# A change to a kernel

A Trainium2 kernel in Tile. Each change is traced through the code before it is run; then its result is given, and at the end why.

## The inputs

From the reference program:

~~~python
D_MODEL = 1024
BATCH = 1
SEQ = 256
DEPTH = 1
CHUNK = 64
EPS = 1e-6
ROPE_THETA = 10000.0
A_HEADS = 8
A_DK = 64
A_DV = 64
CONV_K = 4
B_HEADS = 8
B_KV_HEADS = 2
B_HD = 64
IDX_HEADS = 8
IDX_HD = 64
TOPK_MAX = 256
N_GROUPS = 4
EXPERTS_PER_GROUP = 4
N_EXPERTS = N_GROUPS * EXPERTS_PER_GROUP
TOPK_IN_GROUP = 2
D_EXPERT = 256
A_QK_W = A_HEADS * A_DK
A_V_W = A_HEADS * A_DV
B_Q_W = B_HEADS * B_HD
B_KV_W = B_KV_HEADS * B_HD
CONV_W = 2 * A_QK_W + A_V_W
IN_SPLITS = (
    ("a_q", A_QK_W), ("a_k", A_QK_W), ("a_v", A_V_W), ("a_z", A_V_W),
    ("a_beta", A_HEADS), ("a_alpha", A_HEADS),
    ("b_q", B_Q_W), ("b_k", B_KV_W), ("b_v", B_KV_W),
    ("i_q", IDX_HEADS * IDX_HD), ("i_k", IDX_HD), ("i_w", IDX_HEADS),
    ("gate_a", D_MODEL), ("gate_b", D_MODEL),
)
D_IN = sum(n for _, n in IN_SPLITS)
PLE_DIM = 256
HG_HEADS = 4
HG_DK = 128
HG_DV = 128
HG_KW = HG_HEADS * HG_DK
HG_VW = HG_HEADS * HG_DV
HG_CHUNK = 64
FOX_HEADS = 8
FOX_DH = 64
FOX_BLOCK = 128
def setup_inputs(seed=0):
    out = dict(first_inputs(seed))
    for name, value in second_inputs(seed + 1).items():
        if name != "x":
            out[name + "_2"] = value
    return out
def setup_inputs(seed=0):
    import zlib
    import numpy as np
    out = dict(_drawn_inputs(seed))
    spreads = {}
    factors = {'b_gate': 7.952,
     'a_norm_g': 3.815,
     'norm2_g': 2.89,
     'b_router_expert': 4.98,
     'norm_mix_g_2': 5.257,
     'hg_lb_logits_2': 8.0,
     'hg_onorm_g_2': 8.0,
     'fox_q_norm_g_2': 8.0,
     'fox_k_norm_g_2': 8.0,
     'norm_ffn_g_2': 15.409,
     'norm_ple_g_2': 200.0,
     'w_ple_gate_2': 23.808,
     'p_2': 8.0,
     'w_ple_proj_2': 8.0}
    for name, (base, spread) in spreads.items():
        noise = np.random.default_rng([zlib.crc32(name.encode()), seed]).standard_normal(out[name].shape)
        drawn = base * np.exp(spread * noise) if base else spread * noise
        out[name] = jnp.asarray(drawn.astype(out[name].dtype))
    for name, factor in factors.items():
        out[name] = (out[name] * factor).astype(out[name].dtype)
    return out
~~~

## The kernel

This version passes the check below. Parts that the changes do not touch are left out, as marked.

~~~python
from contextlib import ExitStack
import numpy as np
import concourse.bass as bass
import concourse.tile as tile
from concourse import mybir
from concourse._compat import with_exitstack
F32 = mybir.dt.float32
F32R = mybir.dt.float32r
I32 = mybir.dt.int32
AF = mybir.ActivationFunctionType
ALU = mybir.AluOpType
AX = mybir.AxisListType
PSUM = bass.MemoryType.PSUM
S = 256
D = 1024
EPS = 1e-6
NEG = -1e30
CAP = 64
NE = 16
DFF = 2816
RAW = 1024
NACC = 3
NSM = {"a": 3, "b": 2}
# ... lines 24 to 26 left out
    same = (p[:, None] // 64) == (p[None, :] // 64)
# ... lines 28 to 58 left out
COFF, CST = _constants()
@with_exitstack
def body(ctx, tc, I, out, dbg=None):
    nc = tc.nc
    V, A, G, T, SY = nc.vector, nc.scalar, nc.gpsimd, nc.tensor, nc.sync
    dbg = dbg or {}
    cpool = ctx.enter_context(tc.tile_pool(name="cpool", bufs=1))
    wp = ctx.enter_context(tc.tile_pool(name="wp", bufs=3))
    bp = ctx.enter_context(tc.tile_pool(name="bp", bufs=12))
    sp = ctx.enter_context(tc.tile_pool(name="sp", bufs=6))
    psa = ctx.enter_context(tc.tile_pool(name="psa", bufs=2, space=PSUM))
    pss = ctx.enter_context(tc.tile_pool(name="pss", bufs=2, space=PSUM))
    cnt = [0]
    def nm(s):
        cnt[0] += 1
        return f"{s}{cnt[0]}"
    st = ["a"]
# ... lines 76 to 79 left out
    def b4(shape, dt=F32, n="b"):
        return bp.tile(shape, dt, tag="b4", name=nm(n), bufs=12)
    def a4(shape, dt=F32, n="a"):
        return bp.tile(shape, dt, tag="a4", name=nm(n), bufs=8)
    def sg4(shape, dt=F32, n="sg"):
        return bp.tile(shape, dt, tag="sg", name=nm(n), bufs=4)
    def cv(n="cv"):
        return sp.tile([128, S], F32, tag="cv", name=nm(n), bufs=3)
    def f2(shape, dt=F32, n="f"):
        return sp.tile(shape, dt, tag="f2", name=nm(n), bufs=2)
    def b2(shape, dt=F32, n="c"):
        return sp.tile(shape, dt, tag="b2" + st[0], name=nm(n), bufs=NB2[st[0]])
    def b1(shape, dt=F32, n="d"):
        return sp.tile(shape, dt, tag="b1" + st[0], name=nm(n), bufs=NB1[st[0]])
    def tiny(shape, dt=F32, n="t"):
        n_el = int(np.prod(shape[1:]))
        if n_el > 64:
            return sp.tile(shape, dt, tag="t128", name=nm(n), bufs=4)
        tag, bufs = ("t16", N16) if n_el <= 16 else ("t64", N64)
        return sp.tile(shape, dt, tag=tag + st[0], name=nm(n), bufs=bufs[st[0]])
    def stream(name, g):
        old, st[0] = st[0], name
        for v in g:
            if v:
                break
        st[0] = old
    def acc():
        return psa.tile([128, 512], F32, tag="acc", name=nm("acc"), bufs=NACC)
    def sm():
        return pss.tile([128, 512], F32, tag="sm" + st[0], name=nm("sm"), bufs=NSM[st[0]])
    def show(name, ap, sl=None):
        if name in dbg:
            d = dbg[name]
            SY.dma_start(d if sl is None else d[sl], ap)
    def bcast_row(ap, n, off=0):
        return bass.AP(tensor=ap.tensor, offset=ap.offset + off, ap=[[0, 128], [1, n]])
    cst = cpool.tile([128, CST.shape[1]], F32, name="cst")
    def C(k):
        o, n = COFF[k]
        return cst[:, o:o + n]
    ident = C("ident")
    def gain_row(g):
        gb = b4([128, D], n="g")
        SY.dma_start(gb, bcast_row(g, D))
        return gb
# ... lines 125 to 134 left out
        V.tensor_scalar(yi, v.bitcast(I32), 1, None, op0=ALU.logical_shift_right)
# ... lines 136 to 138 left out
        for _ in range(3):
# ... lines 140 to 146 left out
    DE = float(D * EPS)
    def row_scale(ss):
        v = tiny([128, 1])
        V.scalar_tensor_tensor(v, ss[:, 0:1], DE, ss[:, 1:2], op0=ALU.add, op1=ALU.add)
        return scale_diag(rsqrt(v, [128, 1]))
    def scale_diag(y):
        dg = sp.tile([128, 128], F32, tag="dg", name=nm("dg"), bufs=2)
        V.tensor_scalar(dg, ident, y, float(D ** 0.5), op0=ALU.mult, op1=ALU.mult)
        return y, dg
    def gained(x, gb):
        xg, ss = [], []
        for t in range(2):
            o = b4([128, D], n="xg")
            q = tiny([128, 2])
            for hf in range(2):
                half(x[t], gb, o, q, hf)
            xg.append(o)
            ss.append(q)
        return xg, ss
    def half(x, gb, o, q, hf):
        c = slice(hf * 512, (hf + 1) * 512)
        junk = sp.tile([128, 512], F32, tag="junk", name=nm("junk"), bufs=1)
        A.activation(junk, x[:, c], AF.Square, accum_out=q[:, hf:hf + 1])
        V.tensor_tensor(o[:, c], x[:, c], gb[:, c], op=ALU.mult)
    class HT:
        def __init__(self, nb):
            self.h, self.l = [], []
            for j in range(-(-nb // 4)):
                al = a4 if nb > 8 and j < 4 else b4
                self.h.append(al([128, 4, S], F32R, n="hh"))
                self.l.append(al([128, 4, S], F32R, n="hl"))
        def hi(self, k, a=0, b=S):
            return self.h[k // 4][:, k % 4, a:b]
        def lo(self, k, a=0, b=S):
            return self.l[k // 4][:, k % 4, a:b]
    def norm_in(xg, ss):
        return transpose_in(xg, dg=[row_scale(q)[1] for q in ss])
    def split_psum(ps, hi, lo, g=None):
        if g is None:
            A.activation(hi, ps, AF.Copy)
            V.tensor_tensor(lo, ps, hi.bitcast(F32), op=ALU.subtract)
        else:
            A.activation(hi, ps, AF.Copy, scale=g)
            V.scalar_tensor_tensor(lo, ps, g, hi.bitcast(F32), op0=ALU.mult, op1=ALU.subtract)
    def transpose_in(y, nb=8, ht=None, g=None, dg=None):
        ht = ht or HT(nb)
        for t in range(2):
            for j in range(-(-nb // 4)):
                ps = sm()
                n = min(4, nb - 4 * j)
                for k in range(n):
                    src = y[t][:, (4 * j + k) * 128:(4 * j + k + 1) * 128]
                    if dg is None:
                        T.transpose(ps[:, k * 128:(k + 1) * 128], src, ident)
                    else:
                        T.matmul(ps[:, k * 128:(k + 1) * 128], src, dg[t], start=True, stop=True)
                p3 = ps[:, :n * 128].rearrange("p (k t) -> p k t", k=n)
                split_psum(p3, ht.h[j][:, :n, t * 128:(t + 1) * 128], ht.l[j][:, :n, t * 128:(t + 1) * 128], g)
        return ht
    def wraw():
        return wp.tile([128, RAW], F32, tag="raw", name=nm("raw"), bufs=4)
    def wsplit(raw, n):
        hi = wp.tile([128, RAW], F32R, tag="whi", name=nm("whi"), bufs=4)
        A.activation(hi[:, :n], raw[:, :n], AF.Copy)
        lo = wp.tile([128, RAW], F32R, tag="wlo", name=nm("wlo"), bufs=4)
        V.tensor_tensor(lo[:, :n], raw[:, :n], hi[:, :n].bitcast(F32), op=ALU.subtract)
        return hi, lo
    def wload(src, a, n):
        raw = wraw()
        SY.dma_start(raw[:, :a * n].rearrange("p (a n) -> p a n", a=a), src)
        hi, lo = wsplit(raw, a * n)
        return (hi[:, :a * n].rearrange("p (a n) -> p a n", a=a),
                lo[:, :a * n].rearrange("p (a n) -> p a n", a=a))
    def kchunks(K, n):
        st = RAW // n
        return [(k0, min(st, K - k0)) for k0 in range(0, K, st)]
    def tm(ht, w, c0, n, emit, stag=False):
        K = w.shape[0] // 128
        ps = [acc(), acc()]
        ch = kchunks(K, n)
        late = ch[-4:] if stag else []
        def load(k0, kn):
            return wload(w[k0 * 128:(k0 + kn) * 128, c0:c0 + n].rearrange("(k p) c -> p k c", p=128), kn, n)
        def mms(t, k0, kn, wh, wl):
            a, b = t * 128, (t + 1) * 128
            for k in range(kn):
                kk = k0 + k
                T.matmul(ps[t][:, :n], ht.hi(kk, a, b), wh[:, k], start=kk == 0, stop=False)
                T.matmul(ps[t][:, :n], ht.hi(kk, a, b), wl[:, k], start=False, stop=False)
                T.matmul(ps[t][:, :n], ht.lo(kk, a, b), wh[:, k], start=False, stop=kk == K - 1)
        for k0, kn in ch[:len(ch) - len(late)]:
            w_ = load(k0, kn)
            for t in range(2):
                mms(t, k0, kn, *w_)
        ws = [load(k0, kn) for k0, kn in late]
        for t in range(2):
            for (k0, kn), w_ in zip(late, ws):
                mms(t, k0, kn, *w_)
            emit(t, ps[t][:, :n])
    def fm(ht, w, c0, nb, emit, gb=2):
        K = w.shape[0] // 128
# ... lines 248 to 266 left out
        A.activation(e, a, AF.Exp, scale=-1.0)
        d = tiny(shape)
        V.tensor_scalar(d, e, 2.0, None, op0=ALU.add)
# ... lines 270 to 272 left out
        V.tensor_tensor(z, e, r, op=ALU.mult)
        z2 = tiny(shape)
        V.tensor_tensor(z2, z, z, op=ALU.mult)
# ... lines 276 to 280 left out
        V.tensor_tensor(q, q, z, op=ALU.mult)
        V.scalar_tensor_tensor(o, x, 0.0, q, op0=ALU.max, op1=ALU.add)
    def to_ht(o, g=None):
        return transpose_in(o, 4, g=g)
    def finish_mix(w, c_gate, bias, hT):
        gates = []
        for br in range(2):
            sg = [sg4([128, 4, S]) for _ in range(2)]
            for hf in range(2):
                def em(f, ps, hf=hf, br=br, sg=sg):
                    blk = hf * 4 + f
                    bb = bias[:, br * 8 + blk:br * 8 + blk + 1] if bias is not None else 0.0
                    A.activation(sg[hf][:, f], ps, AF.Tanh, bias=bb, scale=0.5)
                fm(hT, w, c_gate + br * 1024 + hf * 512, 4, em)
            gates.append(sg)
        return gates
    def merge(gates, mg, hB, wa, wb):
        for hf in range(2):
            def em(f, ps, hf=hf):
                g = gates[1][hf][:, f]
                V.scalar_tensor_tensor(g, g, 1.0, ps, op0=ALU.add, op1=ALU.mult)
# ... lines 302 to 305 left out
        for hf in range(2):
            def em(f, ps, hf=hf):
                m = gates[0][hf][:, f]
                V.scalar_tensor_tensor(m, m, 1.0, ps, op0=ALU.add, op1=ALU.mult)
                V.tensor_tensor(m, m, gates[1][hf][:, f], op=ALU.add)
                A.activation(ht.h[hf][:, f], m, AF.Copy)
                V.tensor_tensor(ht.l[hf][:, f], m, ht.h[hf][:, f].bitcast(F32), op=ALU.subtract)
            fm(hA, wa, hf * 512, 4, em)
        yield ht
    def out_proj(ht, w, x, gb, scale):
        xg = [b4([128, D], n="xg") for _ in range(2)]
        ss = [tiny([128, 2]) for _ in range(2)]
        for hf in range(2):
            def em(t, ps, hf=hf):
                c = slice(hf * 512, (hf + 1) * 512)
                V.scalar_tensor_tensor(x[t][:, c], ps, scale, x[t][:, c], op0=ALU.mult, op1=ALU.add)
                half(x[t], gb, xg[t], ss[t], hf)
            tm(ht, w, hf * 512, 512, em, stag=hf == 1)
        return xg, ss
    w_in = I["w_in"][0]
    hT = norm_in(*gained(xt, norm1))
    SY.dma_start(cst[:, 128:], I["cst"][:, 128:])
    prow = cpool.tile([76, 128], F32, name="prow")
    G.dma_start(prow[0:16], I["b_gate"][0].rearrange("(r c) -> r c", c=128))
# ... lines 330 to 336 left out
    bct = cpool.tile([128, sum(n for _, n in bcw)], F32, name="bct")
# ... lines 338 to 342 left out
    posi = cpool.tile([128, 2], I["positions"].dtype, name="posi")
    with nc.allow_non_contiguous_dma(reason="256 positions"):
        G.dma_start(posi, I["positions"][0].rearrange("(a p) -> p a", p=128))
    wr20 = cpool.tile([128, 8, 20], F32, name="wr20")
# ... lines 347 to 350 left out
    par = cpool.tile([128, 76], F32, name="par")
    V.tensor_copy(par, parps[:, 0:76])
    hbg = cpool.tile([128, 18], F32, name="hbg")
# ... lines 354 to 369 left out
    def conv(i, dst):
        def em(f, ps):
            zc = sp.tile([128, S + 3], F32, tag="zc", name=nm("zc"), bufs=2)
            G.memset(zc[:, 0:3], 0.0)
            A.activation(zc[:, 3:], ps, AF.Copy)
            y = cv("cy")
            cw = [par[:, 16 + j * 12 + i * 4 + f:17 + j * 12 + i * 4 + f] for j in range(4)]
            A.activation(y, ps, AF.Copy, scale=cw[3])
            for j in (2, 1, 0):
                V.scalar_tensor_tensor(y, zc[:, j:j + S], cw[j], y, op0=ALU.mult, op1=ALU.add)
            th = cv("ct")
            A.activation(th, y, AF.Tanh, scale=0.5)
            V.scalar_tensor_tensor(dst[:, f], th, 1.0, y, op0=ALU.add, op1=ALU.mult)
# ... lines 383 to 385 left out
    def hv(ap):
        return ap.rearrange("p (b q) -> p q b", q=2)
    oA, oeps = [], []
    def delta():
# ... lines 390 to 403 left out
        LT = a4([128, 2, 2, 4, 64], n="LT")
        QK = a4([128, 2, 2, 4, 64], n="QK")
        eG = a4([128, 4, S], n="eG")
        for t in range(2):
            ts_ = slice(t * 128, (t + 1) * 128)
            tk = []
            for src in (qT, kT):
                ps = sm()
                for b in range(4):
                    T.transpose(ps[:, b * 128:(b + 1) * 128], src[:, b, ts_], ident)
                tk.append(ps)
                junk = b2([128, 8, 64], n="sq")
                A.activation(junk.rearrange("p h d -> p (h d)"), ps, AF.Square)
                ss = tiny([128, 8])
                V.tensor_reduce(ss, junk, axis=AX.X, op=ALU.add)
                if src is qT:
                    oe = tiny([128, 8])
                    V.tensor_scalar(oe, ss, 64 * EPS, 256 * EPS * EPS, op0=ALU.mult, op1=ALU.add)
                    oeps.append(oe)
                else:
                    vv = tiny([128, 8])
                    V.tensor_scalar(vv, ss, 4 * EPS, None, op0=ALU.add)
                    r = rsqrt(vv, [128, 8])
                    ri = tiny([128, 8])
                    V.scalar_tensor_tensor(ri, vv, 0.5, r, op0=ALU.mult, op1=ALU.mult)
                    rk.append(r)
                    rki.append(ri)
            yield
            R = b2([128, 2, 4, 64], n="R")
# ... lines 433 to 448 left out
            V.tensor_tensor(k_, tk[1].rearrange("p (b q d) -> p q b d", q=2, d=64),
                            wk[:, :, :, None].to_broadcast([128, 2, 4, 64]), op=ALU.mult)
            kd.append(k_)
            yield
            br = tiny([128, 8])
# ... lines 454 to 478 left out
        V.tensor_tensor(kG, kT, eG, op=ALU.mult)
        V.tensor_tensor(qG, qT, eG, op=ALU.mult)
        def quads(ap, o):
            V.transpose(o, ap)
# ... lines 483 to 504 left out
        DD = a4([128, 2, 8, 64], n="DD")
        DT = a4([128, 2, 8, 64], n="DT")
        for dst, src in ((DT, Ti), (DD, Ti.rearrange("p i j -> p j i"))):
            Z = b2([128, 16, 2, 16], n="Z")
            V.tensor_tensor(Z, src[:, :, None].to_broadcast([128, 16, 2, 16]),
                            xm[:, None, :, None].to_broadcast([128, 16, 2, 16]), op=ALU.mult)
            Y = b2([128, 16, 2, 16], n="Y")
# ... lines 512 to 514 left out
            d4 = dst.rearrange("p t h (x i) -> p (t h) x i", x=4)
            if dst is DT:
                V.tensor_tensor(d4, y1[:, :, None].to_broadcast([128, 16, 4, 16]),
                                mb[:, None, :, None].to_broadcast([128, 16, 4, 16]), op=ALU.mult)
            else:
                for x in range(4):
                    A.activation(d4[:, :, x], y1, AF.Copy, scale=mb[:, x:x + 1])
            yield
        for s in (16, 32):
            for t in range(2):
                lt = LT[:, t].rearrange("p q b i -> p (q b) i")
                def prod(lh, rh):
                    ps = sm()
                    p3 = ps.rearrange("p (h i) -> p h i", h=8)
                    for h in range(8):
                        for c in range(2):
                            r = slice(c * 64, c * 64 + 64)
                            T.matmul(p3[r, h], lh[r, h], rh[r, h], start=True, stop=True)
                    return p3
                px = prod(lt, DD[:, t])
                X = b2([128, 8, 64], n="X")
# ... lines 536 to 543 left out
        for t in range(2):
# ... lines 545 to 548 left out
            V.tensor_tensor(v_, ps.rearrange("p (b q d) -> p q b d", q=2, d=64),
                            hv(rki[t])[:, :, :, None].to_broadcast([128, 2, 4, 64]), op=ALU.mult)
            vs.append(v_)
        St = b1([128, 4, 64], n="St")
        for n in range(4):
# ... lines 554 to 556 left out
            if c == 0:
                ot = b2([128, 2, 4, 64], n="ot")
                oA.append(ot)
            r = b2([128, 2, 4, 64], n="r")
            if n:
# ... lines 562 to 570 left out
                rr = r
            else:
                rr = vs[t]
            p1 = sm()
# ... lines 575 to 580 left out
            if n < 3:
# ... lines 582 to 586 left out
                if n:
                    V.tensor_tensor(St, St, eG[:, :, n * 64 + 63:n * 64 + 64].to_broadcast([128, 4, 64]), op=ALU.mult)
                    V.tensor_tensor(St, St, p5v, op=ALU.add)
                else:
                    V.tensor_copy(St, p5v)
            p2 = sm()
# ... lines 593 to 596 left out
            if n:
                V.tensor_tensor(ot[pc], ot[pc], p24[pc], op=ALU.add)
            else:
                A.activation(ot[pc], p24[pc], AF.Copy)
            yield
# ... lines 602 to 604 left out
    stream("a", dl_)
    zB = [b4([128, 768], n="zB") for _ in range(2)]
    zI = [sg4([128, 584], n="zI") for _ in range(2)]
    def z_group(z, c0, a, b):
        def em(t, ps):
            A.activation(z[t][:, a:b], ps, AF.Copy)
        tm(hT, w_in, c0 + a, b - a, em)
# ... lines 612 to 629 left out
    PI = 3.1415925
    wr = tiny([128, 2, 32])
    def wrap(r):
        V.tensor_scalar(wr, r, PI, -2.0 * np.pi, op0=ALU.is_gt, op1=ALU.mult)
        V.tensor_tensor(r, r, wr, op=ALU.add)
        V.tensor_scalar(r, r, -PI, PI, op0=ALU.max, op1=ALU.min)
# ... lines 636 to 639 left out
    rcos = cpool.tile([128, 2, 2, 32], F32, name="rcos")
    rsin = cpool.tile([128, 2, 2, 32], F32, name="rsin")
# ... lines 642 to 645 left out
    def rope(t, z, nh):
        aa = b4([128, nh, 2, 32], n="ra")
        bb = b4([128, nh, 2, 32], n="rb")
        z4 = z.rearrange("p h (s d) -> p h s d", s=2)
        V.tensor_tensor(aa, z4, rcos[:, t][:, None].to_broadcast([128, nh, 2, 32]), op=ALU.mult)
        for s in range(2):
            G.tensor_tensor(bb[:, :, s], z4[:, :, 1 - s], rsin[:, t, s][:, None].to_broadcast([128, nh, 32]), op=ALU.mult)
        return aa, bb
    oB = []
    def dsa():
        iqT = b4([128, 4, S], n="iqT")
        kk = b2([128, 2, S], n="kk")
        ikT, bkT = kk[:, 0], kk[:, 1]
        iw = []
        for t in range(2):
            z3 = zI[t][:, 0:576].rearrange("p (h d) -> p h d", d=64)
            aa, bb = rope(t, z3, 9)
            io = b4([128, 10, 64], n="io")
            V.tensor_tensor(io[:, 0:9], aa.rearrange("p h s d -> p h (s d)"), bb.rearrange("p h s d -> p h (s d)"), op=ALU.add)
            G.tensor_copy(io[:, 9], io[:, 8])
            w = tiny([128, 8])
            V.tensor_scalar(w, zI[t][:, 576:584], float(8 ** -0.5 * 64 ** -0.5), None, op0=ALU.mult)
            iw.append(w)
            p0, p1 = sm(), sm()
            for k in range(4):
# ... lines 671 to 675 left out
            yield
        bqT = b4([128, 4, S], n="bqT")
        for t in range(2):
            z3 = zB[t][:, 0:640].rearrange("p (h d) -> p h d", d=64)
# ... lines 680 to 696 left out
        for t in (1, 0):
            n = 128 * (t + 1)
            sc = sc2[:, t]
            for b in range(0, 4, 2):
                for par_ in range(2):
# ... lines 702 to 708 left out
                    for bi in range(2):
                        h = 2 * (b + bi) + par_
                        if b == 0 and bi == 0 and par_ == 0:
                            V.tensor_scalar(sc[:, :n], rl[:, bi, :n], iw[t][:, h:h + 1], None, op0=ALU.mult)
                        else:
                            V.scalar_tensor_tensor(sc[:, :n], rl[:, bi, :n], iw[t][:, h:h + 1], sc[:, :n],
                                                   op0=ALU.mult, op1=ALU.add)
# ... lines 716 to 726 left out
        for t in (1, 0):
# ... lines 728 to 731 left out
            for b in range(0, 4, 2):
                for a_ in range(2):
# ... lines 734 to 738 left out
                    L = b2([128, 2, S], n="L")
# ... lines 740 to 766 left out
    stream("b", dsa())
    st[0] = "b"
    hB = to_ht(oB)
    st[0] = "a"
    sz = [f2([128, 512], n="sz") for _ in range(2)]
    def em(t, ps):
        A.activation(sz[t], ps, AF.Tanh, scale=0.5)
        V.scalar_tensor_tensor(sz[t], sz[t], 1.0, ps, op0=ALU.add, op1=ALU.mult)
    tm(hT, w_in, 1536, 512, em)
    gates = finish_mix(w_in, 3416, hbg, hT)
    mg = []
    mm_ = merge(gates, mg, hB, I["w_proj_a"][0], I["w_proj_b"][0])
    next(mm_)
    oAn = []
    for t in range(2):
        ot = oA[t]
        sq = b2([128, 2, 4, 64], n="osq")
        A.activation(sq, ot, AF.Square)
        ss = tiny([128, 2, 4])
        V.tensor_reduce(ss, sq, axis=AX.X, op=ALU.add)
        ve = tiny([128, 2, 4])
        V.scalar_tensor_tensor(ve, ss, 1.0 / 64, hv(oeps[t][0]), op0=ALU.mult, op1=ALU.add)
        r = rsqrt(ve, [128, 2, 4])
        V.tensor_tensor(ot, ot, r[:, :, :, None].to_broadcast([128, 2, 4, 64]), op=ALU.mult)
        on = b2([128, 512], n="on")
        V.tensor_tensor(on.rearrange("p (b q d) -> p q b d", q=2, d=64), ot,
                        sz[t].rearrange("p (b q d) -> p q b d", q=2, d=64), op=ALU.mult)
        oAn.append(on)
        show("o_a", on, slice(t * 128, (t + 1) * 128))
    hA = to_ht(oAn, hbg[:, 16:17])
    mg.append(hA)
    mT = next(mm_)
    xt = [b4([128, D], n="x") for _ in range(2)]
    for t in range(2):
        SY.dma_start(xt[t], I["x"][0, t * 128:(t + 1) * 128, :])
    xg, ss = out_proj(mT, I["w_out"][0], xt, gain_row(I["norm2_g"]), 0.5)
    for t in range(2):
        show("x1", xt[t], slice(t * 128, (t + 1) * 128))
    def up_raw(ex, j, raw=None):
        raw = raw or wraw()
        r4 = raw.rearrange("p (i k f) -> p i k f", i=2, k=2)
        for i, w in enumerate(("w_exp_gate", "w_exp_up")):
            SY.dma_start(r4[:, i], I[w][0, ex].rearrange("(p k) f -> p k f", k=8)[:, 2 * j:2 * j + 2])
        return raw
    def down_raw(ex, k, tile):
        ws = []
        for hf in range(2):
            w = tile()
            SY.dma_start(w, I["w_exp_down"][0, ex, k * 128:(k + 1) * 128, hf * 512:(hf + 1) * 512])
            ws.append(w)
        return ws
    def b2of(name):
        def tile():
            st[0] = name
            w = b2([128, 512], n="wd")
            st[0] = "a"
            return w
        return tile
    first, fdown = {}, {}
    for j in range(4):
        first[0, j] = up_raw(0, j)
    for j in range(4):
        first[1, j] = up_raw(1, j, a4([128, RAW], n="pre"))
    for k in range(2):
        fdown[0, k] = down_raw(0, k, b2of("b"))
    for j in range(4):
        first[2, j] = up_raw(2, j)
    for k in range(2):
        fdown[1, k] = down_raw(1, k, b2of("a"))
    fdown[2, 0] = down_raw(2, 0, b2of("b"))
    fdown[2, 1] = down_raw(2, 1, b2of("a"))
    for j in range(4):
        first[0, j] = wsplit(first[0, j], RAW)
    lg = sm()
    rs_ = [row_scale(q) for q in ss]
    rn = tiny([128, 2])
    for t in range(2):
        V.tensor_scalar(rn[:, t:t + 1], rs_[t][0], float(D ** 0.5), None, op0=ALU.mult)
        for j in range(2):
            ps = sm()
            for k in range(4):
                T.matmul(ps[:, k * 128:(k + 1) * 128], xg[t][:, (4 * j + k) * 128:(4 * j + k + 1) * 128], rs_[t][1],
                         start=True, stop=True)
            hs = b2([128, 4, 128], n="hs")
            A.activation(hs.rearrange("p k t -> p (k t)"), ps, AF.Copy)
            for k in range(4):
                T.matmul(lg[:, t * 20:(t + 1) * 20], hs[:, k], wr20[:, 4 * j + k], start=j == 0 and k == 0, stop=j == 1 and k == 3)
    rl = tiny([128, 2, 20])
    brt = bass.AP(tensor=bco["b_router_group"].tensor, offset=bco["b_router_group"].offset,
                  ap=[bco["b_router_group"].ap[0], [0, 2], [1, 20]])
    V.tensor_tensor(rl, lg[:, 0:40].rearrange("p (t c) -> p t c", t=2), brt, op=ALU.add)
    four = C("four")[:, None].to_broadcast([128, 2, 4])
    def bc4(m):
        return m[:, :, None].to_broadcast([128, 2, 4])
    def top1(x):
        m = tiny([128, 2])
        V.tensor_reduce(m, x, axis=AX.X, op=ALU.max)
        e = tiny([128, 2, 4])
        V.tensor_tensor(e, x, bc4(m), op=ALU.is_equal)
        V.tensor_tensor(e, e, four, op=ALU.mult)
        f = tiny([128, 2])
        V.tensor_reduce(f, e, axis=AX.X, op=ALU.max)
        V.tensor_tensor(e, e, bc4(f), op=ALU.is_equal)
        return m, e
    gm, goh = top1(rl[:, :, 0:4])
    el = tiny([128, 2, 4, 4])
    el4 = rl[:, :, 4:20].rearrange("p t (g e) -> p t g e", g=4)
    for t in range(2):
        V.tensor_tensor(el[:, t], el4[:, t], goh[:, t, :, None].to_broadcast([128, 4, 4]), op=ALU.mult)
    eg = tiny([128, 2, 4])
    V.tensor_reduce(eg, el.rearrange("p t g e -> p t e g"), axis=AX.X, op=ALU.add)
    em_ = tiny([128, 2])
    V.tensor_reduce(em_, eg, axis=AX.X, op=ALU.max)
    V.tensor_tensor(eg, eg, bc4(em_), op=ALU.subtract)
    A.activation(eg, eg, AF.Exp)
    es = tiny([128, 2])
    V.tensor_reduce(es, eg, axis=AX.X, op=ALU.add)
    V.reciprocal(es, es)
    V.tensor_tensor(eg, eg, bc4(es), op=ALU.mult)
# ... lines 886 to 905 left out
    maxi = cpool.tile([128, 1], I32, name="maxi")
    V.tensor_copy(maxi, maxc)
    pos = cpool.tile([128, 2, 16], F32, name="pos")
    V.tensor_copy(pos, pp[:, 0:32].rearrange("p (t e) -> p t e", t=2))
    fits = tiny([128, 2, 16])
    V.tensor_scalar(fits, pos, float(CAP), None, op0=ALU.is_lt)
    psel = cpool.tile([128, 2, 16], F32, name="psel")
    V.scalar_tensor_tensor(psel, pos, 1.0, both, op0=ALU.add, op1=ALU.mult)
    V.tensor_tensor(psel, psel, fits, op=ALU.mult)
    V.tensor_scalar(psel, psel, -1.0, None, op0=ALU.add)
    hnh = [b4([128, 8, 128], F32R, n="hnh") for _ in range(2)]
    hnl = [b4([128, 8, 128], F32R, n="hnl") for _ in range(2)]
    for t in range(2):
        src = xg[t].rearrange("s (p k) -> s k p", k=8)
        A.activation(hnh[t], src, AF.Copy, scale=rn[:, t:t + 1])
        V.scalar_tensor_tensor(hnl[t], src, rn[:, t:t + 1], hnh[t].bitcast(F32), op0=ALU.mult, op1=ALU.subtract)
# ... lines 922 to 925 left out
    V.tensor_reduce(gsum, ge, axis=AX.X, op=ALU.add)
    ggate = tiny([128, 2])
    V.reciprocal(ggate, gsum)
    den = tiny([128, 2])
    V.tensor_tensor(den, p1_, p2_, op=ALU.add)
    V.reciprocal(den, den)
    V.tensor_tensor(den, den, ggate, op=ALU.mult)
    wts = tiny([128, 2, 2])
    V.tensor_tensor(wts[:, 0], p1_, den, op=ALU.mult)
    V.tensor_tensor(wts[:, 1], p2_, den, op=ALU.mult)
    comb = cpool.tile([128, 2, 16], F32, name="comb")
    sid = cpool.tile([128, 2, 2], I32, name="sid")
    wfit = cpool.tile([128, 2, 2], F32, name="wfit")
    slot = tiny([128, 2, 16])
    V.tensor_tensor(slot, pos, C("e64")[:, None].to_broadcast([128, 2, 16]), op=ALU.add)
    V.tensor_tensor(slot, slot, fits, op=ALU.mult)
    tmp = tiny([128, 2, 16])
    sidf = tiny([128, 2, 2])
    fi = tiny([128, 2, 2])
    for i in range(2):
        V.tensor_tensor(tmp, sel[:, i], slot, op=ALU.mult)
        V.tensor_reduce(sidf[:, i], tmp, axis=AX.X, op=ALU.add)
        V.tensor_tensor(tmp, sel[:, i], fits, op=ALU.mult)
        V.tensor_reduce(fi[:, i], tmp, axis=AX.X, op=ALU.add)
    V.tensor_copy(sid, sidf)
    V.tensor_tensor(wfit, wts, fi, op=ALU.mult)
    for i in range(2):
        V.tensor_tensor(tmp, sel[:, i], wts[:, i, :, None].to_broadcast([128, 2, 16]), op=ALU.mult)
        if i:
            V.tensor_tensor(comb, comb, tmp, op=ALU.add)
        else:
            V.tensor_copy(comb, tmp)
    show("comb", comb[:, 0], slice(0, 128))
    show("comb", comb[:, 1], slice(128, 256))
    nof = tiny([128, 2, 16])
    V.tensor_scalar(nof, fits, -1.0, 1.0, op0=ALU.mult, op1=ALU.add)
    V.tensor_tensor(comb, comb, nof, op=ALU.mult)
    most = nc.values_load(maxi[0:1, 0:1], min_val=0, max_val=S)
    with tc.If(most > CAP):
        hxT = [sg4([128, 4, S], n="hxT") for _ in range(2)]
        for t in range(2):
            for j in range(2):
                ps = sm()
                for k in range(4):
                    T.matmul(ps[:, k * 128:(k + 1) * 128], xg[t][:, (4 * j + k) * 128:(4 * j + k + 1) * 128], rs_[t][1],
                             start=True, stop=True)
                V.tensor_copy(hxT[j][:, :, t * 128:(t + 1) * 128], ps.rearrange("p (k t) -> p k t", k=4))
        for ex in range(NE):
            hh = []
            for w in ("w_exp_gate", "w_exp_up"):
                pf = [acc(), acc()]
                for j in range(2):
                    raw = sg4([128, RAW], n="fraw")
                    r3 = raw.rearrange("p (k f) -> p k f", k=4)
                    SY.dma_start(r3, I[w][0, ex, j * 512:(j + 1) * 512, :].rearrange("(k p) f -> p k f", p=128))
                    for f in range(2):
                        for k in range(4):
                            T.matmul(pf[f][:, :S], r3[:, k, f * 128:(f + 1) * 128], hxT[j][:, k],
                                     start=j == 0 and k == 0, stop=j == 1 and k == 3)
                hh.append(pf)
            ax = f2([128, 2, S], n="ax")
            for f in range(2):
                A.activation(ax[:, f], hh[0][f][:, :S], AF.Silu)
                V.tensor_tensor(ax[:, f], ax[:, f], hh[1][f][:, :S], op=ALU.mult)
            rd = []
            for f in range(2):
                raw = sg4([128, RAW], n="fraw")
                SY.dma_start(raw, I["w_exp_down"][0, ex, f * 128:(f + 1) * 128, :])
                rd.append(raw)
            for t in range(2):
                for hf in range(2):
                    c = slice(hf * 512, (hf + 1) * 512)
                    py = acc()
                    for f in range(2):
                        T.matmul(py, ax[:, f, t * 128:(t + 1) * 128], rd[f][:, c], start=f == 0, stop=f == 1)
                    V.scalar_tensor_tensor(xt[t][:, c], py, comb[:, t, ex:ex + 1], xt[t][:, c], op0=ALU.mult, op1=ALU.add)
    ydr = tc.dram_tile([NE * CAP, D], F32, name="ydr")
    xgs = {}
    def gather(g):
        oh = b4([128, 2, 4, 64], F32R, n="oh")
        for t in range(2):
            V.tensor_tensor(oh[:, t], C("iota")[:, None].to_broadcast([128, 4, 64]),
                            psel[:, t, 4 * g:4 * g + 4][:, :, None].to_broadcast([128, 4, 64]), op=ALU.is_equal)
        xg = [a4([128, 2, 4, 2, 64], F32R, n="xg") for _ in range(4)]
        for k in range(8):
            ps = sm()
            p4 = ps.rearrange("p (e i s) -> p e i s", e=4, i=2)
            for i, src in enumerate((hnh, hnl)):
                for t in range(2):
                    T.matmul(p4[:, :, i], src[t][:, k], oh[:, t], start=t == 0, stop=t == 1)
            dst = xg[k // 2][:, k % 2].rearrange("p e i s -> p (e i s)")
            if k % 2:
                V.tensor_copy(dst, ps)
            else:
                A.activation(dst, ps, AF.Copy)
        xgs[g] = xg
    def up(ex):
        g, e = divmod(ex, 4)
        ph = acc()
        for j in range(4):
            hi, lo = first.pop((ex, j), None) if ex == 0 else wsplit(first.pop((ex, j), None) or up_raw(ex, j), RAW)
            for k in range(2):
                for w in (hi, lo):
                    T.matmul(ph, xgs[g][j][:, k, e].rearrange("p i s -> p (i s)"),
                             w.rearrange("p (i k f) -> p i k f", i=2, k=2)[:, :, k],
                             start=j == 0 and k == 0 and w is hi, stop=j == 3 and k == 1 and w is lo)
        return ph
    def act(ph):
        hs = b2([128, 512], n="hs")
        A.activation(hs, ph, AF.Copy)
        pa = sm()
        for b in range(4):
            T.matmul(pa[:, b * 64:(b + 1) * 64], hs[:, b * 128:(b + 1) * 128], C("i64"), start=True, stop=True)
        sl = tiny([128, 128])
        A.activation(sl, pa[:, 0:128], AF.Silu)
        aT = tiny([128, 2, 64])
        V.tensor_tensor(aT.rearrange("p k s -> p (k s)"), sl, pa[:, 128:256], op=ALU.mult)
        return aT
    def down(ex, aT):
        yo = b4([64, D], n="yo")
        pys = [acc(), acc()]
        for k in range(2):
            ws = fdown.pop((ex, k), None)
            if ws is None:
                raw = wraw()
                SY.dma_start(raw, I["w_exp_down"][0, ex, k * 128:(k + 1) * 128, :])
                ws = [raw[:, 0:512], raw[:, 512:1024]]
            for hf in range(2):
                T.matmul(pys[hf][0:64], aT[:, k], ws[hf], start=k == 0, stop=k == 1)
        A.activation(yo[:, 0:512], pys[0][0:64], AF.Copy)
        V.tensor_copy(yo[:, 512:1024], pys[1][0:64])
        SY.dma_start(ydr[ex * CAP:(ex + 1) * CAP, :], yo)
    gather(0)
    prev = None
    for ex in range(NE):
        ph = up(ex)
        if prev is not None:
            down(ex - 1, prev)
        prev = act(ph)
        if ex % 4 == 2 and ex < 12:
            gather(ex // 4 + 1)
    down(NE - 1, prev)
    for t in range(2):
        for i in range(2):
            yg = b4([128, D], n="yg")
            G.indirect_dma_start(out=yg, out_offset=None, in_=ydr,
                                 in_offset=bass.IndirectOffsetOnAxis(ap=sid[:, i, t:t + 1], axis=0))
            V.scalar_tensor_tensor(xt[t], yg, wfit[:, i, t:t + 1], xt[t], op0=ALU.mult, op1=ALU.add)
    for t in range(2):
        show("x2", xt[t], slice(t * 128, (t + 1) * 128))
    w2 = I["w_in_2"][0]
    gf, gm_ = gain_row(I["final_norm_g"]), gain_row(I["norm_mix_g_2"])
    xf, ss = gained(xt, gf)
    xdr = tc.dram_tile([S, D], F32, name="xdr")
    dgs = []
    for t in range(2):
        sg2 = tiny([128, 1])
        xm2 = b4([128, D], n="xm")
        A.activation(xm2, xf[t], AF.Square, accum_out=sg2)
        V.tensor_tensor(xm2, xf[t], gm_, op=ALU.mult)
        v = tiny([128, 2])
        V.scalar_tensor_tensor(v[:, 0:1], ss[t][:, 0:1], DE, ss[t][:, 1:2], op0=ALU.add, op1=ALU.add)
        V.scalar_tensor_tensor(v[:, 1:2], v[:, 0:1], EPS, sg2, op0=ALU.mult, op1=ALU.add)
        y = rsqrt(v, [128, 2])
        dgs.append(scale_diag(y[:, 1:2])[1])
        rf = tiny([128, 1])
        V.tensor_scalar(rf, y[:, 0:1], float(D ** 0.5), None, op0=ALU.mult)
        A.activation(xt[t], xf[t], AF.Copy, scale=rf)
        show("x3", xt[t], slice(t * 128, (t + 1) * 128))
        SY.dma_start(xdr[t * 128:(t + 1) * 128, :], xt[t])
        xf[t] = xm2
    if "stop3" in dbg:
# ... lines 1098 to 1101 left out
    V.tensor_tensor(mx, l0, l1, op=ALU.max)
    e0 = tiny([128, 4])
    e1 = tiny([128, 4])
    V.tensor_tensor(e0, l0, mx, op=ALU.subtract)
    V.tensor_tensor(e1, l1, mx, op=ALU.subtract)
    A.activation(e0, e0, AF.Exp)
    A.activation(e1, e1, AF.Exp)
    V.tensor_tensor(e1, e1, e0, op=ALU.add)
    V.reciprocal(e1, e1)
    V.tensor_tensor(e0, e0, e1, op=ALU.mult)
# ... lines 1112 to 1114 left out
    V.tensor_tensor(lb2, e0, lb1, op=ALU.add)
# ... lines 1116 to 1122 left out
    def em(f, ps):
        th = cv("fth")
        A.activation(th, ps, AF.Tanh, scale=0.5)
        V.tensor_scalar(fg[:, f], th, lb1[:, f:f + 1], lb2[:, f:f + 1], op0=ALU.mult, op1=ALU.add)
        V.tensor_scalar(kT[:, f], th, nlb1[:, f:f + 1], olb2[:, f:f + 1], op0=ALU.mult, op1=ALU.add)
    fm(hT, w2, 512, 4, em)
    def em(f, ps):
        th = cv("qth")
        A.activation(th, ps, AF.Tanh, scale=0.5)
        V.scalar_tensor_tensor(qT[:, f], th, 1.0, ps, op0=ALU.add, op1=ALU.mult)
    fm(hT, w2, 0, 4, em)
    oF, oH = [], []
    def hgrn():
# ... lines 1136 to 1163 left out
        SF = b2([128, 4, 128], n="SF")
        ps = sm()
# ... lines 1166 to 1168 left out
        ST = [b2([128, 4, 128], n="ST") for _ in range(2)]
# ... lines 1170 to 1175 left out
        W = a4([128, 4, S], n="W")
# ... lines 1177 to 1190 left out
        for s in (32, 16, 8, 4, 2, 1):
# ... lines 1192 to 1198 left out
            W = a4([128, 4, S], n="W")
# ... lines 1200 to 1211 left out
        for t in range(2):
# ... lines 1213 to 1225 left out
            V.tensor_tensor(oh_, po.rearrange("p (h d) -> p h d", d=128), r[:, :, None].to_broadcast([128, 4, 128]), op=ALU.mult)
            oH.append(oh_)
            yield
    hl = hgrn()
    stream("a", hl)
    zq = [b4([128, 16, 64], n="zq") for _ in range(2)]
    zv = [b4([128, 520], n="zv") for _ in range(2)]
    for j in range(4):
        def em(t, ps, j=j):
            a, b = j * 386, (j + 1) * 386
            q = zq[t].rearrange("p h d -> p (h d)")
            if b <= 1024:
                A.activation(q[:, a:b], ps, AF.Copy)
            elif a >= 1024:
                A.activation(zv[t][:, a - 1024:b - 1024], ps, AF.Copy)
            else:
                A.activation(q[:, a:1024], ps[:, :1024 - a], AF.Copy)
                A.activation(zv[t][:, 0:b - 1024], ps[:, 1024 - a:], AF.Copy)
        tm(hT, w2, 2048 + j * 386, 386, em)
    hv_ = [b2([128, 512], n="hv") for _ in range(2)]
    def em(t, ps):
        A.activation(hv_[t], ps, AF.Copy)
    tm(hT, w2, 1024, 512, em)
    stream("a", hl)
    def fox():
# ... lines 1251 to 1257 left out
        yield
        fqT = b4([128, 4, S], n="fqT")
        fkT = b4([128, 4, S], n="fkT")
        gq = tiny([128, 1])
        V.tensor_scalar(gq, par[:, 72:73], 0.125, None, op0=ALU.mult)
        for t in range(2):
            sq = b4([128, 16, 64], n="fsq")
            A.activation(sq, zq[t], AF.Square)
            ss = tiny([128, 16])
# ... lines 1267 to 1291 left out
        cdr = tc.dram_tile([8, S], F32, name="cdr")
        SY.dma_start(cdr, cT)
        cr = [b4([128, 4, S], n="cr") for _ in range(2)]
        for i in range(2):
            SY.dma_start(cr[i].rearrange("p h s -> p (h s)"), bcast_row(cdr, 4 * S, off=i * 4 * S))
        c0 = b4([128, 8, 128], n="c0")
        for i in range(2):
            G.tensor_tensor(c0[:, 4 * i:4 * i + 4], cr[i][:, :, 0:128], C("tri")[:, None].to_broadcast([128, 4, 128]), op=ALU.add)
            G.tensor_tensor(cr[i][:, :, 128:256], cr[i][:, :, 128:256], C("tri")[:, None].to_broadcast([128, 4, 128]), op=ALU.add)
        yield
        for t in (1, 0):
# ... lines 1303 to 1306 left out
            for b in range(0, 4, 2):
                for a_ in range(2):
# ... lines 1309 to 1313 left out
                    L = b2([128, 2, S], n="L")
                    for bi in range(2):
                        h = 2 * (b + bi) + a_
                        crow = cr[h // 4][:, h % 4] if t else c0[:, h]
                        V.scalar_tensor_tensor(L[:, bi, :n], pp[:, bi * 256:bi * 256 + n], cc[:, t, h:h + 1], crow,
                                               op0=ALU.add, op1=ALU.subtract)
# ... lines 1320 to 1344 left out
    stream("b", fox())
    st[0] = "b"
    hB = to_ht(oF)
    st[0] = "a"
    hg = [f2([128, 512], n="hg") for _ in range(2)]
    def em(t, ps):
        A.activation(hg[t], ps, AF.Tanh, scale=0.5)
        V.scalar_tensor_tensor(hg[t], hg[t], 1.0, ps, op0=ALU.add, op1=ALU.mult)
# ... lines 1353 to 1362 left out
    hA = to_ht(oH, hbg[:, 17:18])
    mg.append(hA)
    mT = next(mm_)
    x2 = [b4([128, D], n="x") for _ in range(2)]
    for t in range(2):
        SY.dma_start(x2[t], xdr[t * 128:(t + 1) * 128, :])
    xg, ss = out_proj(mT, I["w_out_2"][0], x2, gain_row(I["norm_ffn_g_2"]), 0.5)
    for t in range(2):
        show("x4", x2[t], slice(t * 128, (t + 1) * 128))
    pt_ = [b1([128, 256], n="pt") for _ in range(2)]
    for t in range(2):
        SY.dma_start(pt_[t], I["p_2"][0, 0, t * 128:(t + 1) * 128, :])
    pH = transpose_in(pt_, 2)
    pp_ = [b4([128, D], n="pp") for _ in range(2)]
    for hf in range(2):
        def em(t, ps, hf=hf):
            A.activation(pp_[t][:, hf * 512:(hf + 1) * 512], ps, AF.Copy, scale=0.5)
        tm(pH, I["w_ple_proj_2"][0], hf * 512, 512, em)
    hT = norm_in(xg, ss)
    wg, wu = I["w_ffn_gate_2"][0], I["w_ffn_up_2"][0]
    aT = HT(22)
    for g in range(6):
        nb = 4 if g < 5 else 2
        gs = sg4([128, 4, S], n="gs")
        ac = sg4([128, 4, S], n="ac")
        def em(f, ps):
            A.activation(gs[:, f], ps, AF.Silu)
        fm(hT, wg, g * 512, nb, em)
        def em(f, ps):
            V.tensor_tensor(ac[:, f], gs[:, f], ps, op=ALU.mult)
        fm(hT, wu, g * 512, nb, em)
        A.activation(aT.h[g][:, :nb], ac[:, :nb], AF.Copy)
        V.tensor_tensor(aT.l[g][:, :nb], ac[:, :nb], aT.h[g][:, :nb].bitcast(F32), op=ALU.subtract)
    xg, ss = out_proj(aT, I["w_ffn_down_2"][0], x2, gain_row(I["norm_ple_g_2"]), 1.0)
    for t in range(2):
        show("x5", x2[t], slice(t * 128, (t + 1) * 128))
    hP = norm_in(xg, ss)
    for hf in range(2):
        def em(t, ps, hf=hf):
            c = slice(hf * 512, (hf + 1) * 512)
            th = b2([128, 512], n="th")
            A.activation(th, ps, AF.Tanh, scale=0.5)
            V.scalar_tensor_tensor(th, th, 1.0, pp_[t][:, c], op0=ALU.add, op1=ALU.mult)
            V.tensor_tensor(x2[t][:, c], x2[t][:, c], th, op=ALU.add)
            SY.dma_start(out[0, t * 128:(t + 1) * 128, c], x2[t][:, c])
        tm(hP, I["w_ple_gate_2"][0], hf * 512, 512, em, stag=True)
_INS = ['x', 'positions', 'norm1_g', 'w_in', 'b_gate', 'conv_w', 'a_log', 'dt_bias', 'a_norm_g', 'w_proj_a', 'w_proj_b',
        'w_out', 'norm2_g', 'w_router_group', 'b_router_group', 'w_router_expert', 'b_router_expert', 'w_exp_gate',
        'w_exp_up', 'w_exp_down', 'final_norm_g', 'p_2', 'norm_mix_g_2', 'w_in_2', 'hg_lb_logits_2', 'hg_onorm_g_2',
        'fox_f_bias_2', 'fox_q_norm_g_2', 'fox_k_norm_g_2', 'w_branch_a_2', 'w_branch_b_2', 'w_out_2', 'norm_ffn_g_2',
        'w_ffn_gate_2', 'w_ffn_up_2', 'w_ffn_down_2', 'norm_ple_g_2', 'w_ple_gate_2', 'w_ple_proj_2']
def kernel(**inputs):
# ... lines 1415 to 1417 left out
    arrays, I = {}, {}
    for name in _INS:
        a = np.ascontiguousarray(inputs[name])
        arrays[f"in_{name}"] = a
        I[name] = nc.dram_tensor(f"in_{name}", a.shape, mybir.dt.from_np(a.dtype), kind="ExternalInput").ap()
    arrays["in_cst"] = CST
    I["cst"] = nc.dram_tensor("in_cst", CST.shape, F32, kind="ExternalInput").ap()
    out = nc.dram_tensor("out_0", (1, S, D), F32, kind="ExternalOutput").ap()
# ... lines 1426 to 1430 left out
~~~

## The check

Each version is built for the chip and then run in the instruction-level simulator with its race detector on. The run must end, and the outputs must be finite and agree with the reference within bounds. A version can fail by a data race, a semaphore race, a deadlock, NaN or inf, wrong values, a read of memory that it has not written, or a refusal by the build. The simulator fills memory that was never written with NaN and refuses most reads of bytes that still belong to an earlier tile. Tile gives a tile its slot at its first write; tiles of one tag take their slots in the order in which the code first writes them, while other ready work may be reordered; a deadlock over slots is found when the kernel is built.

## Change 1, to the kernel above

~~~diff
--- before.py
+++ after.py
@@ -962,7 +962,7 @@
     V.tensor_tensor(comb, comb, nof, op=ALU.mult)
     most = nc.values_load(maxi[0:1, 0:1], min_val=0, max_val=S)
     with tc.If(most > CAP):
-        hxT = [sg4([128, 4, S], n="hxT") for _ in range(2)]
+        hxT = [b4([128, 4, S], n="hxT") for _ in range(2)]
         for t in range(2):
             for j in range(2):
                 ps = sm()
@@ -975,7 +975,7 @@
             for w in ("w_exp_gate", "w_exp_up"):
                 pf = [acc(), acc()]
                 for j in range(2):
-                    raw = sg4([128, RAW], n="fraw")
+                    raw = b4([128, RAW], n="fraw")
                     r3 = raw.rearrange("p (k f) -> p k f", k=4)
                     SY.dma_start(r3, I[w][0, ex, j * 512:(j + 1) * 512, :].rearrange("(k p) f -> p k f", p=128))
                     for f in range(2):
@@ -989,7 +989,7 @@
                 V.tensor_tensor(ax[:, f], ax[:, f], hh[1][f][:, :S], op=ALU.mult)
             rd = []
             for f in range(2):
-                raw = sg4([128, RAW], n="fraw")
+                raw = b4([128, RAW], n="fraw")
                 SY.dma_start(raw, I["w_exp_down"][0, ex, f * 128:(f + 1) * 128, :])
                 rd.append(raw)
             for t in range(2):
~~~

### Trace

1. The diff, hunk by hunk.
 - Hunk 1: the two `hxT` tiles, `[128, 4, S]` F32, move from pool `bp` tag `sg` (4 slots) to pool `bp` tag `b4` (12 slots).
 - Hunk 2: the gate and up weight tile `raw`, `[128, RAW]` F32, moves from `sg` to `b4`. It is allocated per expert, per weight and per `j`.
 - Hunk 3: the down weight tile `raw`, two per expert, makes the same move.
 - No index, PSUM tag, engine or dtype changes.

2. Slot size. `[128, 4, S]` is 4·256·4 = 4096 bytes per partition, and `[128, RAW]` is 1024·4 = 4096. Tag `b4` already holds `[128, D]` tiles, also 4096 bytes. Tag `sg` keeps its 4 slots and its size through `gates`, `gs` and `ac`, which are `[128, 4, S]`. The space of `bp` is therefore unchanged.

3. Which `b4` tiles are live when the `tc.If` is entered?
 - `xt`: 2, from `xt = [b4([128, D], n="x") for _ in range(2)]`. They are read and written inside the If and again after the gathers.
 - `xg`: 2, from `out_proj`. They are read inside the If by the `T.matmul(... xg[t] ...)` lines.
 - `hnh`: 2 and `hnl`: 2, written before the If and read later by `gather`.
 
 That makes 8.

4. Can an older `b4` tile still hold a slot? The norm2 gain row has its last read in `half`, inside `out_proj`. `mT` is last read by the matmuls of that `tm`. `hA` and `hB` feed `merge`, which ends at `mT = next(mm_)`. `hT` is next assigned for the second layer, and its last first-layer read is `finish_mix`. `zB`, `iqT`, `bqT`, `aa`, `bb` and `io` belong to the finished `dsa`. None has a printed reader inside or after the If. Parts of `dsa` and `merge`, and the lines near 886 to 905 and 922 to 925, are left out; no printed line shows another survivor. So 12 − 8 = 4 slots are free.

5. The If body over 4 slots.
 - `hxT[0]` and `hxT[1]` take two slots at their first `V.tensor_copy` and stay live until the up matmuls of expert 15. Two slots remain for `raw`.
 - Expert 0, `w_exp_gate`: `j=0` takes slot A and `j=1` takes slot B. Each is read by eight matmuls into `pf`.
 - `w_exp_up`: `j=0` needs A, whose readers are the gate `j=0` matmuls. Those need only A and `hxT[0]`, so A comes free. `j=1` takes B likewise.
 - Down: `rd[0]` and `rd[1]` must be live together through `py`. They take A and B after the up matmuls, which do not wait on `rd`.
 - Expert 1 reuses A after all four `py` groups of expert 0. Experts 7 and 15 repeat this.
 
 The peak is 8 + 2 + 2 = 12, exactly the tag's count. The old arrangement also left two slots for `raw`: 4 of `sg` minus 2 for `hxT`.

6. Does a wait inside the If depend on something after it? The body is scheduled as one unit, so a slot held for a later reader cannot be freed inside it. The only such holders are `xt`, `hnh` and `hnl`, already in the 8. The prefetched `first` and `fdown` tiles use tags `raw`, `whi`, `wlo`, `a4`, `b2a` and `b2b`, so they take no `b4` slot. The rotating pair needs nothing from outside.

7. After the If. `gather(0)` allocates `oh = b4(...)`, then come `yo` and `yg`. First writes in one tag follow code order, so `oh` follows the last `raw`. By then `hxT`, both `raw` slots and the outer `xg` have no readers, leaving 6 slots held. The inner `xg` in `gather` is a local in tag `a4`. When the branch is not taken, `hxT` and `raw` are neither written nor read.

8. Is every byte read written first? `hxT[j][:, :, t * 128:(t + 1) * 128]` is filled for t = 0, 1 and k = 0..3, all 4·256 elements. The gate and up DMA fills all of `r3`, 4·256 columns, and the down DMA fills all 1024. The refill of A by `SY.dma_start` after matmul reads is a reuse across tiles, which Tile's release orders by semaphore.

9. Operand rules. The moved matmul operands stay F32 in SBUF, in pool `bp` as before. The PSUM tiles `pf`, `py` and `ps` are untouched, so bank use is the same. The Trainium skill's SBUF page asks for an operand start at a multiple of its element size; 4096-byte slots keep that for F32.

10. Weighing. No fault was met. The riskiest access is the `rd` pair, which needs the eleventh and twelfth `b4` slots at once while `hxT` holds two. It is closed by the 8 live tiles and by the up matmuls releasing A and B before `rd` is written. The remaining doubt is a `b4` survivor in left-out lines, which would turn the pair into a slot deadlock. The forecast is that the version passes.

Verdict before the run: it passes the check (chance of passing: 90 in 100).

### Result

The version deadlocked.

~~~text
DeadlockException: Deadlock detected!
Tile whi981_4784 (needed by I-4785, InstActivation from kernel.py::210) is waiting for a slot of tag 'whi' of pool 'wp' (bufs=4); all of that tag's slots are held by whi652_3340, whi654_3344, whi656_3348, whi658_3352.
Tile raw1026_4947 (needed by I-4948, InstDMACopy from kernel.py::809) is waiting for a slot of tag 'raw' of pool 'wp' (bufs=4); all of that tag's slots are held by raw640_3312, raw641_3315, raw642_3318, raw643_3321.
Tile hxT716_3567 (needed by I-3566, BassTileConditionalBlock from kernel.py::964) is waiting for a slot of tag 'b4' of pool 'bp' (bufs=12); only 8 of that tag's slots are held (by hnh702_3504, hnh703_3505, hnl704_3506, hnl705_3507, x589_3106, x590_3107, xg592_3112, xg593_3113), but this control-flow block can't start until as many are free as its body uses.
If the tiles on a line above must be live at the same time, raise bufs= for their tag or give some of them another tag.
  line 1426, in kernel: with tile.TileContext(nc) as tc:
~~~

## Trying a fix

The `hxT716` line says the conditional block cannot start until as many `b4` slots are free as its body uses. Eight of 12 are held by `x`, `xg`, `hnh` and `hnl`; four are free. The body creates 2 `hxT`, 64 gate and up `raw` and 32 down `raw` tiles: 98 in `b4`. Although two `raw` slots suffice in rotation, the block likely reserves up to all 12. `xt`, `hnh` and `hnl` are read after it, so those slots never come free. Hunks 2 and 3 brought the excess. The `whi` and `raw` lines follow: prefetched weights await experts behind the block. A repair must cap the body's `b4` tiles at four: two `hxT` and two weight tiles refilled throughout, in both `raw` places.

~~~diff
--- before.py
+++ after.py
@@ -964,4 +964,5 @@
     with tc.If(most > CAP):
         hxT = [b4([128, 4, S], n="hxT") for _ in range(2)]
+        fraw = [b4([128, RAW], n="fraw") for _ in range(2)]
         for t in range(2):
             for j in range(2):
@@ -976,5 +977,5 @@
                 pf = [acc(), acc()]
                 for j in range(2):
-                    raw = b4([128, RAW], n="fraw")
+                    raw = fraw[j]
                     r3 = raw.rearrange("p (k f) -> p k f", k=4)
                     SY.dma_start(r3, I[w][0, ex, j * 512:(j + 1) * 512, :].rearrange("(k p) f -> p k f", p=128))
@@ -990,5 +991,5 @@
             rd = []
             for f in range(2):
-                raw = b4([128, RAW], n="fraw")
+                raw = fraw[f]
                 SY.dma_start(raw, I["w_exp_down"][0, ex, f * 128:(f + 1) * 128, :])
                 rd.append(raw)
~~~

The body now creates four `b4` tiles, and 8 + 4 = 12, so the block can start. Each refill of `fraw` waits for the matmuls that read its previous weights, an order Tile tracks inside a tile, and every refill covers all 1024 columns. `bp` keeps its size. The new risk is the exact fit: one unseen `b4` holder would block it again, but the message lists only eight. Passing is likely. Chance of passing: 90 in 100.

The patched version passed the check.

The pass confirms that a body creating four `b4` tiles can start beside eight held; it settles neither the full-ring count nor whether the branch ran, and the version was not run on a chip. The patch cures the fault for the check and keeps every tile in `b4`. Beside the eight held slots and the two `hxT`, the tag had only two slots for weights in any case. "A repair must cap" overstates, as it asks for two weight tiles in `b4`: weight tiles in another tag could also do. No other `tc.If` is printed.

## Why change 1 failed

Whether a conditional block is admitted depends on the tag's free slots against what the whole body uses, less its tiles that already hold slots; the message gives this rule in short. Peak lifetimes inside the body do not decide it. Before the change the tiles were in `sg`, whose earlier printed users, `zI` and `gates`, had finished, so all 4 slots could be free and the body could use the whole ring.

On a chip. The build stops while the instructions are being ordered, so no program exists and nothing reaches a chip.

The trace in hindsight. Step 5 went wrong. "The peak is 8 + 2 + 2 = 12, exactly the tag's count" counts lifetimes inside the body, where slots are handed on from tile to tile. As a peak of live tiles it holds, but it does not show that the block can start. That a block is admitted on its peak of live tiles was assumed. Step 6 said that the body "is scheduled as one unit", but asked only whether a slot is freed inside it, not how many must be free before it starts.

The warning was printed: `sg` could empty before the block, while `b4` could not, since steps 3 and 4 rightly counted 8 slots held. The remark that both arrangements leave two slots for `raw` hid that difference.

Step 6's "The rotating pair needs nothing from outside" and step 10's closing of the `rd` pair rest on the same lifetime count. Step 10's doubt about a further survivor was misplaced. In the patched version the body creates just two weight tiles, so the four tiles that it creates equal the peak that step 5 counted for it.

To carry over. When tiles are added to a `tc.If` body or moved there to another tag, or when more tiles of its tags are held across it, compare the slots of that tag that can be free before the block starts with what the whole body uses (at most `bufs`), less its tiles that already hold slots. Tiles written before the block and read in it stay held, and so can those read only after it, as `hnh` and `hnl` did here; and a count of peak lifetimes inside the body does not show that the block can start.
